# A change to a kernel

A Trainium2 kernel in raw Bass. Each change is traced through the code before it is run; then its result is given, and at the end why.

## The inputs

From the reference program:

~~~python
D_MODEL = 1024
BATCH = 1
SEQ = 512
DEPTH = 1
EPS = 1e-6
A_GROUPS = 8
A_GROUP_DIM = D_MODEL // A_GROUPS
A_WIDTH = A_GROUPS * A_GROUP_DIM
CHUNK = 128
B_HEADS = 8
B_HEAD_DIM = D_MODEL // 16
B_V_DIM = 2 * B_HEAD_DIM
QK_WIDTH = B_HEADS * 2 * B_HEAD_DIM
B_WIDTH = B_HEADS * B_V_DIM
Q_BLOCK = 128
IN_COLS = 2 * A_WIDTH + 2 * QK_WIDTH + B_WIDTH
N_GROUPS = 4
EXPERTS_PER_GROUP = 8
N_EXPERTS = N_GROUPS * EXPERTS_PER_GROUP
TOP_K = 2
D_EXPERT = D_MODEL // 4
MOE_BLOCK = 128
CHUNK_2 = 64
SB_BLOCK = 128
DN_HEADS = 4
DN_DK = 128
DN_DV = 128
DN_CONV = 4
SB_HEADS = 8
SB_DH = 64
DN_WIDTH = DN_HEADS * DN_DV
SB_WIDTH = SB_HEADS * SB_DH
N_BRANCH = 2
A_QKV1 = 2 * DN_HEADS * DN_DK + DN_WIDTH
A_Z1 = A_QKV1 + DN_WIDTH
A_B1 = A_Z1 + DN_HEADS
A_A1 = A_B1 + DN_HEADS
B_QKV1 = A_A1 + 3 * SB_WIDTH
B_Z1 = B_QKV1 + SB_WIDTH
G1 = B_Z1 + N_BRANCH * D_MODEL
PROJ_WIDTH = G1
_drawn_inputs = setup_inputs
def setup_inputs(seed=0):
    out = dict(first_inputs(seed))
    for name, value in second_inputs(seed + 1).items():
        if name != "x":
            out[name + "_2"] = value
    return out
def setup_inputs(seed=0):
    import zlib
    import numpy as np
    out = dict(_drawn_inputs(seed))
    spreads = {}
    factors = {'v_norm_g': 3.841,
     'b_s': 3.051,
     'q_norm_g': 4.395,
     'k_norm_g': 2.943,
     'lambda_k1': 5.281,
     'lambda_q2': 5.657,
     'sub_norm_g': 4.047,
     'b_gate': 3.865,
     'b_rg': 6.009,
     'b_re': 4.889,
     'norm_gain_2': 5.877,
     'b_gate_2': 8.0,
     'dn_out_gain_2': 8.0,
     'sb_q_gain_2': 8.0,
     'sb_k_gain_2': 8.0}
    for name, (base, spread) in spreads.items():
        noise = np.random.default_rng([zlib.crc32(name.encode()), seed]).standard_normal(out[name].shape)
        drawn = base * np.exp(spread * noise) if base else spread * noise
        out[name] = __import__('jax').numpy.asarray(drawn.astype(out[name].dtype))
    for name, factor in factors.items():
        out[name] = (out[name] * factor).astype(out[name].dtype)
    return out
~~~

## The kernel

This version passes the check below. Parts that the changes do not touch are left out, as marked.

~~~python
import collections
from contextlib import ExitStack
import concourse.bass as bass
import concourse.mybir as mybir
F32 = mybir.dt.float32
F32R = mybir.dt.float32r
I32 = mybir.dt.int32
U32 = mybir.dt.uint32
ALU = mybir.AluOpType
ACT = mybir.ActivationFunctionType
AX_X = mybir.AxisListType.X
MUL, ADD, SUB, MAX, MIN = ALU.mult, ALU.add, ALU.subtract, ALU.max, ALU.min
P = 128
BANKS = 8
BANK = 512
EPS = 1e-6
NEG = -1.0e30
class Signal:
    def __init__(self, sem, step=1):
        self.sem, self.step, self.count, self.at, self.counting = sem, step, 0, {}, True
    def mark(self, *event):
        self.count += self.step
        if event:
            assert self.counting or self.at[event] >= self.count, event
            if self.counting:
                self.at[event] = self.count
        return self.sem, self.step
    def also(self, *event):
        if self.counting:
            self.at[event] = self.count
    def now(self):
        return self.sem, self.count
    def __getitem__(self, event):
        event = event if isinstance(event, tuple) else (event,)
# ... lines 35 to 38 left out
    def wait_ge(self, sem, value):
        if value > self.past.get(sem.name, 0):
            self.past[sem.name] = value
            self.e.wait_ge(sem, value)
# ... lines 43 to 54 left out
class Banks:
    def __init__(self):
        self.of = {}
        self.begin()
    def begin(self):
        self.full, self.inside, self.before = collections.deque(range(BANKS)), [None] * BANKS, {}
    def take(self, key):
        b = self.full.popleft()
        self.before[key], self.inside[b], self.of[key] = self.inside[b], key, b
    def filled(self, key):
        self.full.append(self.of[key])
def build(nc, x, norm1_g, w_in, v_norm_g, w_s, b_s, q_norm_g, k_norm_g, lambda_q1, lambda_k1,
# ... lines 67 to 71 left out
    sb = lambda name, shape, dt=F32: ctx.enter_context(nc.sbuf_tensor(name, shape, dt))
    SEQ, D = x.shape[1], x.shape[2]
    NT = SEQ // P
    KD = D // P
    HB = 4
# ... lines 77 to 86 left out
    EXTRA = (SEQ * TOPK) // (CAP + 1)
# ... lines 88 to 90 left out
    DH, DK = a_log_2.shape[1], 128
# ... lines 92 to 94 left out
    LEVELS = 6
    NB = 2 * DH
    N16 = NT * DH
# ... lines 98 to 104 stand in the diff
    raw = sb("raw", [P, NR, UNIT])
    whi = sb("whi", [P, NS, UNIT], F32R)
    wlo = sb("wlo", [P, NS, UNIT], F32R)
    hthi = sb("hthi", [P, KD, SEQ], F32R)
    htlo = sb("htlo", [P, KD, SEQ], F32R)
    with nc.sbuf_tensor("y_plain", [P, 2, KD, SEQ], F32) as y_plain:
        pass
    yhi = sb("yhi", [P, KD, SEQ], F32R)
    ylo = sb("ylo", [P, KD, SEQ], F32R)
    m_all = sb("merged", [P, KD * SEQ])
    W = sb("work", [P, 4, UNIT])
    T = sb("scratch", [P, 5632])
# ... lines 117 to 122 left out
    PS = ctx.enter_context(nc.psum_tensor("PS", [P, BANKS, BANK], F32))
# ... lines 124 to 154 left out
    def column(name, ap, n):
        at = v_at[0]
# ... lines 157 to 159 left out
    for name, ap, n in (
# ... lines 161 to 167 left out
        at = column(name, ap, n)
        column_loads.append((vrows[at:at + n, :], ap))
    for name, g in (("q1", q_norm_g), ("k1", k_norm_g), ("q2", sb_q_gain_2), ("k2", sb_k_gain_2)):
        at = column(name, g, 1)
        for half in range(2):
            column_loads.append((vrows[at:at + 1, 64 * half:64 * half + 64], g))
    assert v_at[0] <= P
    g1, gv, bg, g2, g3, bg2 = (columns[n] for n in ("g1", "gv", "bg", "g2", "g3", "bg2"))
# ... lines 176 to 200 left out
    ba, dta = small(NT, NB), small(2 * DH)
# ... lines 202 to 209 left out
    xv = x.rearrange("b (i p) d -> p (b i) d", p=P)
    xs = W[:, 0:2, :].rearrange("p a n -> p (a n)").rearrange("p (i d) -> p i d", i=NT)
    xw = W[:, 2:4, :].rearrange("p a n -> p (a n)").rearrange("p (i d) -> p i d", i=NT)
# ... lines 213 to 219 stand in the diff
    def matrix(name, src, rows_, c0):
        unit[name] = len(units), rows_ // BANK
# ... lines 222 to 224 left out
    def expert_up(n):
        unit["up", n] = len(units), 2
        for kh in range(2):
            units.append([
                (lambda a, j=j: a.rearrange("p (j k f) -> p j k f", j=2, k=HB)[:, j],
                 w[0, n].rearrange("(p k) f -> p k f", k=KD)[:, HB * kh:HB * kh + HB, :])
# ... lines 231 to 243 left out
    for half in range(2):
# ... lines 245 to 292 left out
    def split_place(j):
# ... lines 294 to 296 left out
        if s == NS + 2:
            return tuple(a[:, HB:2 * HB, :].rearrange("p k n -> p (k n)") for a in (yhi, ylo))
        at = slice(HB * (s - NS), HB * (s - NS) + HB)
        return tuple(a[:, at, :].rearrange("p k n -> p (k n)") for a in (hthi, htlo))
# ... lines 301 to 317 stand in the diff
        return PS[:, bank.of[key] if not pe.counting else 0, :]
    def emptied(key):
        done = ("out", *(key or ()))
        return ve[done] if done in ve.at else ac[done] if done in ac.at else (pe.sem, 0)
# ... lines 322 to 328 left out
    dist, dist_i = T[:, 0:BANK], W[:, 3, 0:BANK].bitcast(I32)
# ... lines 330 to 334 left out
    qT = W[:, 1, :].rearrange("p (c n) -> p c n", c=HB)
    kT = W[:, 2, :].rearrange("p (c n) -> p c n", c=HB)
# ... lines 337 to 342 stand in the diff
    iot_i, toki = SI[:, 0:CAP], SI[:, 64:64 + NT]
    slot_i = SI[:, 72:72 + 2 * NT]
# ... lines 345 to 366 left out
    NAT = tiles(W[:, 0:3, :].rearrange("p a n -> p (a n)"))
# ... lines 368 to 370 left out
    bat = T[0:NB, 3584:3584 + SEQ]
# ... lines 372 to 375 left out
    places += [y_plain[:, a, n, :] for a in range(2) for n in range(KD)]
    places = [heads(a) for a in places]
    S, vn = places.pop(0), places.pop(0)
    sets = [places[12:24], places[0:12]]
# ... lines 380 to 386 stand in the diff
    sq_out = T[:, 0:UNIT]
    tmp2 = T[:, UNIT:UNIT + 2 * BANK].rearrange("p (u n) -> p u n", u=2)
# ... lines 389 to 393 left out
    widths = [SEQ - P * j for j in range(NT)]
    offs = [sum(widths[:j]) for j in range(NT)]
    SPW = sum(widths)
# ... lines 397 to 402 left out
    def tensor(e):
        on = Waits(e)
        def fresh(*key):
            bank.take(key)
            on.wait_ge(*emptied(bank.before[key]))
            return PS[:, bank.of[key], :]
# ... lines 409 to 411 left out
        def passes(o, lh, ll, rh, rl, start, stop):
            e.matmul(o, lh, rh, start=start, stop=False)
            e.matmul(o, lh, rl, start=False, stop=False)
            return e.matmul(o, ll, rh, start=False, stop=stop)
        def normalise(tag):
            on.wait_ge(*po["ident"])
            on.wait_ge(*ve[tag, "xs"])
            for k in range(KD):
                ps = fresh(tag, k)
# ... lines 421 to 423 left out
                bank.filled((tag, k))
                if tag == "n2" and k:
                    router(k - 1)
        def router(k):
            on.wait_ge(*wr_got["all"])
            on.wait_ge(*ve["out", "n2", k])
# ... lines 430 to 488 stand in the diff
            kt = n * HB
            for c in range(HB):
                cols = slice(c * P, c * P + P)
                ps = fresh(name, b, c)
                for kk in range(kt):
                    wh, wl = parts[kk // HB]
                    on.wait_ge(*ve["lo", j0 + kk // HB])
                    on.wait_ge(*ready)
                    m = passes(ps, hthi[:, kk, cols], htlo[:, kk, cols], wh[:, kk % HB, :], wl[:, kk % HB, :],
                               kk == 0, kk == kt - 1)
# ... lines 499 to 506 left out
        on.wait_ge(*vec_got["all"])
        on.wait_ge(*po["ident"])
        ps = fresh("vectors")
        e.transpose(ps[:, 0:P], vrows[:, :], ident).then_inc(*pe.mark("vectors"))
        bank.filled(("vectors",))
        normalise("n1")
        h_ready = ve["out", "n1", KD - 1]
# ... lines 514 to 549 left out
        def scores(b, n):
# ... lines 551 to 567 left out
        def times_v(b, n):
# ... lines 569 to 578 left out
            if i == NT - 1:
                bank.filled(("o", b, h))
        def finish(b, n):
# ... lines 582 to 584 left out
            ps = fresh("yb", b * 4 + h)
            on.wait_ge(*ve["out", "o", b, h])
            for i in range(NT):
# ... lines 588 to 600 stand in the diff
                on.wait_ge(*ve["lam"])
                e.matmul(ps[:, 0:1], ones[0:1, :], lam3[0:1, :], start=True, stop=True).then_inc(*pe.mark("nlam"))
                bank.filled(("nlam",))
                product("ua", 1, True, yhi, ylo, by_k=lambda k: ve["ya", k])
            product("k", half, False, hthi, htlo, h_ready)
            turn_block("q", half, W[:, 0, :], ve["q", half, "normed"])
# ... lines 607 to 612 stand in the diff
                next(beside, None)
                next(beside, None)
                if 0 <= n - 2 < STEPS:
                    turn_weights(half, n - 2)
# ... lines 617 to 629 stand in the diff
        normalise("n2")
        router(KD - 1)
        for i in range(NT):
            m = e.matmul(PS[0:NG + NE, bank.of["logits",], i * P:i * P + P], router_bias, ones[0:1, :], start=False,
                         stop=i == NT - 1)
        m.then_inc(*pe.mark("logits"))
        bank.filled(("logits",))
        ps = fresh("lg")
# ... lines 638 to 643 left out
        ps = fresh("rank")
        rp = ps[:, 0:(NT + 1) * NE].rearrange("p (i e) -> p i e", i=NT + 1)
        on.wait_ge(*ve["both"])
        on.wait_ge(*po["upper"])
# ... lines 648 to 653 left out
        ps = fresh("info")
# ... lines 655 to 675 left out
        def up(n):
            u, j0 = n % 2, unit["up", n][0]
            ps = fresh("up", n)
            for kh in range(2):
                j = j0 + kh
                wh, wl = (a.rearrange("p (j k f) -> p j k f", j=2, k=HB) for a in split_place(j))
                on.wait_ge(*ve["lo", j])
                on.wait_ge(*ve["tokens", n])
                for k in range(HB):
                    kk = kh * HB + k
# ... lines 686 to 690 left out
        def down(n):
            u, j = n % 2, unit["down", n][0]
            wh, wl = (a.rearrange("p (k n) -> p k n", k=2) for a in split_place(j))
            for half in range(2):
                bank.take(("down", n, half))
            for half in range(2):
                cols, key = slice(half * BANK, half * BANK + BANK), ("down", n, half)
# ... lines 698 to 722 left out
        with e.If(v):
            more = Waits(e)
            for j in range(EXTRA):
# ... lines 726 to 741 left out
                for half in range(2):
                    cols = slice(half * BANK, half * BANK + BANK)
# ... lines 744 to 748 left out
        h_ready = ve["out", "n3", KD - 1]
# ... lines 750 to 762 left out
        ps = fresh("ba")
# ... lines 764 to 768 left out
        ps = fresh("dta")
# ... lines 770 to 773 left out
        ps = fresh("bat")
# ... lines 775 to 781 left out
        ps = fresh("sums")
# ... lines 783 to 883 left out
        chains, beside = [chain(0), chain(1)], beside_steps()
# ... lines 885 to 889 left out
        for _ in beside:
# ... lines 891 to 899 left out
        def product_around(name, b, hi, lo, ready, early):
            j0, n = unit[name, b]
            for c in range(HB):
                bank.take((name, b, c))
            for kh in range(2):
                j = j0 + kh
                wh, wl = halves(j)
                for c in range(HB):
                    key = name, b, c
# ... lines 909 to 912 left out
                    for k in range(HB):
                        kk, cols = kh * HB + k, slice(c * P, c * P + P)
# ... lines 915 to 989 left out
    def vector(e):
        on = Waits(e)
        tt, ts, stt = e.tensor_tensor, e.tensor_scalar, e.scalar_tensor_tensor
# ... lines 993 to 998 left out
        def split():
            j = next_unit[0]
            next_unit[0] += 1
            hi, lo = split_place(j)
            on.wait_ge(*ac["hi", j])
            tt(lo, raw_place(j), as_f32(hi), SUB).then_inc(*ve.mark("lo", j))
# ... lines 1005 to 1009 left out
        def inverse_root(tag, n):
            v, _, y, h = (rms_tmp[:, i * 32:i * 32 + n] for i in range(4))
# ... lines 1012 to 1019 left out
        def normalise(tag, gains, before=()):
# ... lines 1021 to 1048 left out
        e.tensor_copy(vcols, inside("vectors")[:, 0:P]).then_inc(*ve.mark("out", "vectors"))
# ... lines 1050 to 1101 left out
            e.tensor_copy(dist, dist_i).then_inc(*ve.mark("dist"))
        def scores(b, n):
# ... lines 1104 to 1132 left out
        def normalise_head(b, n):
# ... lines 1134 to 1141 left out
            if b * 4 + h:
                on.wait_ge(*pe["yb", b * 4 + h - 1])
            tt(tiles(ON), tiles(inside("o", b, h)), bc(r, [P, NT, P]), MUL).then_inc(*ve.mark("out", "o", b, h))
        def finish(b, n):
            h, i = steps[n]
            if i < NT - 1:
                return
            hh = b * 4 + h
            on.wait_ge(*ac["yb hi", hh])
# ... lines 1151 to 1168 stand in the diff
                gains_and_distances()
                split()
                split()
            split()
            split()
            group_norm("k", half, f"k{half}", W[:, 3, :], SQ, HD)
# ... lines 1175 to 1180 stand in the diff
                next(beside, None)
                next(beside, None)
# ... lines 1183 to 1189 stand in the diff
                    finish(half, n - 5)
# ... lines 1191 to 1197 stand in the diff
            for b in range(2):
                for _ in range(halves):
                    split()
                for c in range(HB):
# ... lines 1202 to 1208 stand in the diff
                    tt(mg[:, k, :], mg[:, k, :], tmp, ADD).then_inc(*ve.mark(event, "sum", k))
                    if c:
# ... lines 1211 to 1221 stand in the diff
            split()
            for c in range(HB):
                cols = slice(b * BANK, b * BANK + BANK)
                on.wait_ge(*pe["wo", b, c])
                on.wait_ge(*xw_got["all"])
                tt(x1[:, c, cols], inside("wo", b, c), xw[:, c, cols], ADD).then_inc(*ve.mark("out", "wo", b, c))
# ... lines 1228 to 1234 left out
        on.wait_ge(*po["count"])
# ... lines 1236 to 1301 left out
        cur, step = 0, 1
        while step < NE:
# ... lines 1304 to 1306 left out
            cur, step = 1 - cur, 2 * step
# ... lines 1308 to 1350 left out
        for n in range(2):
            of = slice(n * NT, (n + 1) * NT)
# ... lines 1353 to 1392 left out
        for _ in range(LENT_SPLIT):
# ... lines 1394 to 1415 left out
        with e.If(v):
            more = Waits(e)
            for j in range(EXTRA):
# ... lines 1419 to 1430 left out
                for half in range(2):
                    cols = slice(half * BANK, half * BANK + BANK)
# ... lines 1433 to 1505 left out
        for n in range(2):
            part, tag = NAT[:, :, n * NH:(n + 1) * NH], f"len{n}"
# ... lines 1508 to 1635 left out
        chains, beside = [chain(0), chain(1)], beside_steps()
# ... lines 1637 to 1641 left out
        for _ in beside:
# ... lines 1643 to 1679 left out
        def stick_out(pair):
            on.wait_ge(*pe["yb2", pair])
            tt(OUT_, inside("yb2", pair), ZB[:, pair, :], MUL).then_inc(*ve.mark("out", "yb2", pair))
            on.wait_ge(*ac["yb2 hi", pair])
            tt(ylo[:, 4 + pair, :], OUT_, as_f32(yhi[:, 4 + pair, :]), SUB).then_inc(*ve.mark("yb2", pair))
# ... lines 1685 to 1696 left out
        for b in range(2):
            split()
            for c in range(HB):
# ... lines 1700 to 1702 left out
                tt(mg[:, k, :], inside("u2a", b, c), gate[:, k, :], MUL).then_inc(*ve.mark("out", "u2a", b, c))
        ve.also("first merged")
# ... lines 1705 to 1711 stand in the diff
                    split()
            for c in range(HB):
                cols = slice(b * BANK, b * BANK + BANK)
                on.wait_ge(*pe["out", b, c])
                on.wait_ge(*x2_got["all"])
                tt(xw[:, c, cols], inside("out", b, c), xw[:, c, cols], ADD).then_inc(*ve.mark("result", b, c))
                ve.also("out", "out", b, c)
    def scalar(e):
        on = Waits(e)
# ... lines 1721 to 1723 left out
        def act(o, i, f, bias=0.0, scale=1.0, accum_out=None):
            need = {ACT.Exp: "natural_log_exp_and_others", ACT.Ln: "natural_log_exp_and_others",
                    ACT.Sigmoid: "sigmoid_and_others"}.get(f)
            if need and need != table[0]:
                table[0] = need
                e.preload_act_table_set(need)
            if accum_out is None:
                return e.activation(o, i, f, bias=bias, scale=scale)
            return e.activation(o, i, f, bias=bias, scale=scale, accum_out=accum_out)
        def split():
            j = next_unit[0]
            next_unit[0] += 1
            hi, _ = split_place(j)
            on.wait_ge(*raw_got[raw_slot[j]][j])
            if split_prior[j] is not None:
                on.wait_ge(*pe["unit", split_prior[j]])
            if split_slot[j] >= NS and split_prior[j] is None:
                on.wait_ge(*pe["info"])
            act(hi, raw_place(j), ACT.Copy).then_inc(*ac.mark("hi", j))
        def root(tag, n):
            v, l, y, _ = (rms_tmp[:, i * 32:i * 32 + n] for i in range(4))
# ... lines 1745 to 1748 left out
        def normalise(tag, gains, ready, before=()):
# ... lines 1750 to 1816 left out
        def turn_weights(b, n):
# ... lines 1818 to 1822 left out
            act(AT[:, n % 2, 0:w], inside("weights", b, n)[:, 0:w], ACT.Copy).then_inc(
# ... lines 1824 to 1840 left out
        def finish(b, n):
            h, i = steps[n]
            if i < NT - 1:
                return
            hh = b * 4 + h
# ... lines 1846 to 1872 stand in the diff
            if half:
                free = [pe["yb", 3], ve["weights", 0, STEPS - 1], pe["times v", 0, STEPS - 1],
                        pe["weights", 0, STEPS - 1], ve["out", "yb", 3]]
            else:
# ... lines 1877 to 1882 stand in the diff
                    split()
                    for c in range(HB):
                        on.wait_ge(*pe["ua", b, c])
                        act(mg[:, b * HB + c, :], inside("ua", b, c), ACT.Copy).then_inc(*ac.mark("out", "ua", b, c))
# ... lines 1887 to 1889 left out
            natural_block("k", half, W[:, 3, :], SQ, [ve["q", half, "normed"], ve["dist"], po["dist"]])
            root(f"k{half}", 32)
            split()
            split()
# ... lines 1894 to 1899 stand in the diff
                if 0 <= n - 2 < STEPS:
                    turn_weights(half, n - 2)
# ... lines 1902 to 1908 stand in the diff
                    finish(half, n - 5)
# ... lines 1910 to 1921 stand in the diff
                    split()
                for c in range(HB):
                    k = b * HB + c
                    on.wait_ge(*ve[event, "sum", k])
                    on.wait_ge(*free)
                    act(hthi[:, k, :], mg[:, k, :], ACT.Copy).then_inc(*ac.mark(event, "hi", k))
        merge_second(2, "merged", pe["gb", 1, HB - 1])
# ... lines 1929 to 1936 left out
        def bring(n):
# ... lines 1938 to 1940 left out
            act(GHI[:, n % 2], HF, ACT.Copy).then_inc(*ac.mark("tokens hi", n))
        def hand_over(n):
            on.wait_ge(*pe["hidden", n])
            act(HHI[:, n % 2], inside("hidden", n)[:, 0:2 * CAP].rearrange("p (k n) -> p k n", k=2),
                ACT.Copy).then_inc(*ac.mark("hidden hi", n))
# ... lines 1946 to 1950 left out
        def down(n):
# ... lines 1952 to 1954 left out
            for half in range(2):
                cols = slice(half * BANK, half * BANK + BANK)
# ... lines 1957 to 1962 left out
        for _ in range(LENT_SPLIT):
# ... lines 1964 to 2038 left out
        act(ab, ab, ACT.Ln, bias=1.0).then_inc(*ac.mark())
# ... lines 2040 to 2098 left out
        def beside_steps():
            before = None
            for name in ("qb", "kb"):
                dst = tiles(beside_nat[name])
                for c in range(HB):
# ... lines 2104 to 2111 left out
                    before = "sums", name, c
# ... lines 2113 to 2122 left out
        chains, beside = [chain(0), chain(1)], beside_steps()
# ... lines 2124 to 2128 left out
        for _ in beside:
# ... lines 2130 to 2142 left out
        def stick_softplus(h, j):
# ... lines 2144 to 2151 left out
            act(l, l, ACT.Ln, bias=1.0).then_inc(*ac.mark("softplus", h, j))
# ... lines 2153 to 2161 left out
        for h in range(SBH + 1):
            for j in backward:
# ... lines 2164 to 2167 left out
                if j == NT - 2 and h and (h - 1) % 2:
# ... lines 2169 to 2172 left out
                    act(OUT_, inside("stick out", pair), ACT.Copy).then_inc(*ac.mark("out", "stick out", pair))
                if j == 0 and h and h % 2 == 0:
                    pair = (h - 1) // 2
                    on.wait_ge(*ve["out", "yb2", pair])
                    act(yhi[:, 4 + pair, :], OUT_, ACT.Copy).then_inc(*ac.mark("yb2 hi", pair))
        gates("g2a", bg2, 0, [pe["stick values", SBH - 1], pe["yb2", 3]])
# ... lines 2179 to 2185 stand in the diff
    def gpsimd(e):
        on = Waits(e)
        def settle():
            on.wait_ge(*po.now())
        e.memset(ident, 0.0).then_inc(*po.mark())
        settle()
        e.affine_select(out=ident, in_=ident, compare_op=ALU.not_equal, fill=1.0, base=0, pattern=[[-1, P]],
                        channel_multiplier=1).then_inc(*po.mark("ident"))
        settle()
        e.memset(ones, 1.0).then_inc(*po.mark("ones"))
        settle()
        e.affine_select(out=upper, in_=ones, compare_op=ALU.is_gt, fill=0.0, base=0, pattern=[[1, P]],
                        channel_multiplier=-1).then_inc(*po.mark("upper"))
        on.wait_ge(*ws_got["all"])
        e.affine_select(out=wsn, in_=wsn, compare_op=ALU.is_ge, fill=0.0, base=0, pattern=[[0, G_A], [-1, P]],
                        channel_multiplier=1).then_inc(*po.mark("spatial"))
        e.memset(zrows, 0.0).then_inc(*po.mark())
        settle()
        for n in range(8):
            e.dma_start(y_dram[NE * CAP:, :].rearrange("(n p) d -> n p d", n=8)[n], zrows).then_inc(*yz_put.mark())
        yz_put.also("all")
# ... lines 2207 to 2209 left out
        e.iota(dist_i, pattern=[[1, BANK]], base=-(SEQ - P), channel_multiplier=-1).then_inc(*po.mark("iota"))
        on.wait_ge(*ve["dist"])
        e.affine_select(out=dist, in_=dist, compare_op=ALU.is_ge, fill=NEG, base=SEQ - P, pattern=[[-1, BANK]],
# ... lines 2213 to 2222 stand in the diff
            on.wait_ge(*xn_put["all"])
            if n > 2:
                on.wait_ge(*pe["bring", n - 3])
            e.indirect_dma_start(out=XG[:, u, :], out_offset=None, in_=xn_dram,
                                 in_offset=bass.IndirectOffsetOnAxis(ap=idx[:, n:n + 1], axis=0)).then_inc(
                *xg_got[u].mark(n))
# ... lines 2229 to 2234 left out
        on.wait_ge(*pe["unit", TWO - 1])
        on.wait_ge(*yo_put[0][NE - 2])
        on.wait_ge(*yo_put[1][NE - 1])
        v = e.value_load(ov_ids[0:1, EXTRA:EXTRA + 1], min_val=0, max_val=EXTRA)
        with e.If(v):
            more = Waits(e)
            for j in range(EXTRA):
                if j:
                    more.wait_ge(*ov_y[j - 1])
                e.indirect_dma_start(out=oxg, out_offset=None, in_=xn_dram,
                                     in_offset=bass.IndirectOffsetOnAxis(ap=idx[:, NE + j:NE + j + 1], axis=0)
                                     ).then_inc(*ov_xg.mark(j))
            more.wait_ge(*ov_y[EXTRA - 1])
        for i in range(NT):
            for n in range(2):
                e.indirect_dma_start(out=YG[:, i, n, :], out_offset=None, in_=y_dram,
                                     in_offset=bass.IndirectOffsetOnAxis(ap=slot_u[:, n * NT + i:n * NT + i + 1],
                                                                         axis=0)).then_inc(*y_got[i].mark(n))
        on.wait_ge(*ve["out", "n3", KD - 1])
        ii, jj = T[:, 0:P].bitcast(I32), T[:, P:2 * P].bitcast(I32)
        e.iota(ii, pattern=[[1, P]], base=0, channel_multiplier=0).then_inc(*po.mark())
        e.iota(jj, pattern=[[0, P]], base=0, channel_multiplier=1).then_inc(*po.mark("distance"))
    def sync(e):
        on = Waits(e)
        def load(j):
            if raw_prior[j] is not None and raw_prior[j] < LATE <= j and raw_slot[j]:
                on.wait_ge(*pe["turned", "kb" if raw_slot[j] == 2 else "qb", 0, HB - 1])
            elif raw_prior[j] is not None:
                on.wait_ge(*ve["lo", raw_prior[j]])
# ... lines 2264 to 2266 left out
            for place, src in units[j]:
                e.dma_start(place(raw_place(j)), src).then_inc(*raw_got[raw_slot[j]].mark(j))
        for i in range(NT):
            e.dma_start(m_all[:, i * D:(i + 1) * D], xv[:, i, :]).then_inc(*x_got[i].mark(i))
        on.wait_ge(*ve["rows"])
        for place, src in column_loads + row_loads:
            e.dma_start(place, src).then_inc(*vec_got.mark())
        vec_got.also("all")
        e.dma_start(wba, W_IN2[:, B_A:B_A + NB].rearrange("(k p) n -> p k n", p=P)).then_inc(*ba_got.mark("all"))
        for j in range(NR + NS):
            load(j)
        e.dma_start(wsn, w_s[0].rearrange("g t s -> t g s")).then_inc(*ws_got.mark())
# ... lines 2279 to 2296 stand in the diff
        on.wait_ge(*ve["n2", "xs"])
        e.dma_start(xn_dram.rearrange("(i p) d -> p i d", p=P), xs).then_inc(*xn_put.mark("all"))
# ... lines 2299 to 2302 left out
        on.wait_ge(*pe["unit", TWO - 1])
        on.wait_ge(*yo_put[0][NE - 2])
        on.wait_ge(*yo_put[1][NE - 1])
        on.wait_ge(*yz_put["all"])
        v = e.value_load(ov_ids[0:1, EXTRA:EXTRA + 1], min_val=0, max_val=EXTRA)
        with e.If(v):
            more = Waits(e)
            for j in range(EXTRA):
# ... lines 2311 to 2317 left out
                more.wait_ge(*ov_ve["down", j, 1])
                e.dma_start(y_dram[(NE + j) * CAP:(NE + j + 1) * CAP, :], oxg).then_inc(*ov_y.mark(j))
            more.wait_ge(*ov_y[EXTRA - 1])
        on.wait_ge(*ve["x2", NT - 1])
# ... lines 2322 to 2330 left out
        for b in range(2):
            for c in range(HB):
                cols = slice(b * BANK, b * BANK + BANK)
# ... lines 2334 to 2342 left out
    with nc.Block() as block:
        @block.sync
        def _(e):
            sync(e)
        @block.tensor
        def _(e):
            tensor(e)
        @block.vector
        def _(e):
            vector(e)
        @block.scalar
        def _(e):
            scalar(e)
        @block.gpsimd
        def _(e):
# ... lines 2358 to 2364 left out
def kernel(**inputs):
# ... lines 2366 to 2370 left out
    for name in INPUTS:
        a = np.ascontiguousarray(inputs[name])
        arrays[f"in_{name}"] = a
        args.append(nc.dram_tensor(f"in_{name}", a.shape, mybir.dt.from_np(a.dtype),
                                   kind="ExternalInput").ap())
# ... lines 2376 to 2380 left out
~~~

## The check

Each version is built for the chip and then run in the instruction-level simulator with its race detector on. The run must end, and the outputs must be finite and agree with the reference within bounds. A version can fail by a data race, a semaphore race, a deadlock, NaN or inf, wrong values, a read of memory that it has not written, or a refusal by the build. The simulator fills memory that was never written with NaN and refuses most reads of bytes that still belong to an earlier tile.

## Change 1, to the kernel above

~~~diff
--- before.py
+++ after.py
@@ -98,7 +98,7 @@
     NH = DH * DK
     xn_dram = nc.dram_tensor("xn_scratch", [SEQ, D], F32, kind="Internal").ap()
     y_dram = nc.dram_tensor("y_scratch", [SLOTS, D], F32, kind="Internal").ap()
-    gate_dram = nc.dram_tensor("gate_scratch", [2, KD, P, SEQ], F32, kind="Internal").ap()
+    gate_dram = nc.dram_tensor("gate_scratch", [KD, P, SEQ], F32, kind="Internal").ap()
     x2_dram = nc.dram_tensor("x2_scratch", [SEQ, D], F32, kind="Internal").ap()
     NR, NS = 3, 2
     LENT_RAW, LENT_SPLIT = 2, 3
@@ -213,7 +213,8 @@
     x1 = m_all[:, :].rearrange("p (i d) -> p i d", i=NT)
     mg = m_all[:, :].rearrange("p (k n) -> p k n", k=KD)
     gate = W[:, 0:2, :].rearrange("p a n -> p (a n)").rearrange("p (k n) -> p k n", k=KD)
-    gate_a = W[:, 2:4, :].rearrange("p a n -> p (a n)").rearrange("p (k n) -> p k n", k=KD)
+    gate_a = [y_plain[:, k // HB, HB + k % HB, :] for k in range(KD)]
+    gate_b = W[:, 1:3, :].rearrange("p a n -> p (a n)").rearrange("p (k n) -> p k n", k=KD)
     h2t = W[:, 2:4, :].rearrange("p a n -> p (a n)").rearrange("p (k n) -> p k n", k=KD)
     merge_tmp = T[:, 4608:4608 + 2 * BANK].rearrange("p (a n) -> p a n", a=2)
     units, unit = [], {}
@@ -301,17 +302,18 @@
     pe, ve, ac, po = (Signal(sem(f"{n}_done")) for n in ("tensor", "vector", "scalar", "pool"))
     landing = lambda name: Signal(sem(f"{name}_landed"), 16)
     x_got = [landing(f"x_tile{i}") for i in range(NT)]
-    vec_got, ba_got, ws_got, yz_put, wr_got, gate_got, xw_got, xn_put, x2_put, x2_got, out_put = (
-        landing(n) for n in ("vectors", "ba", "spatial", "zeros", "router", "gate", "xw", "xn", "x2", "x2w", "out"))
+    vec_got, ba_got, ws_got, yz_put, wr_got, xw_got, xn_put, x2_put, x2_got, out_put = (
+        landing(n) for n in ("vectors", "ba", "spatial", "zeros", "router", "xw", "xn", "x2", "x2w", "out"))
     raw_got = [landing(f"raw{s}") for s in range(NR + LENT_RAW)]
     gate_put = [landing(f"gate_out{i}") for i in range(2)]
+    gate_got = [landing(f"gate_in{b}") for b in range(2)]
     xg_got = [landing(f"tokens{i}") for i in range(3)]
     yo_put = [landing(f"expert_out{i}") for i in range(2)]
     y_got = [landing(f"y_tile{i}") for i in range(NT)]
     ov_pe, ov_ve, ov_ac = (Signal(sem(f"over_{n}")) for n in ("tensor", "vector", "scalar"))
     ov_xg, ov_w, ov_y = (landing(f"over_{n}") for n in ("tokens", "weights", "rows"))
-    signals = [pe, ve, ac, po, *x_got, vec_got, ba_got, ws_got, yz_put, wr_got, gate_got, xw_got, xn_put, x2_put,
-               x2_got, out_put, *raw_got, *gate_put, *xg_got, *yo_put, *y_got, ov_pe, ov_ve, ov_ac, ov_xg, ov_w,
+    signals = [pe, ve, ac, po, *x_got, vec_got, ba_got, ws_got, yz_put, wr_got, xw_got, xn_put, x2_put,
+               x2_got, out_put, *raw_got, *gate_put, *gate_got, *xg_got, *yo_put, *y_got, ov_pe, ov_ve, ov_ac, ov_xg, ov_w,
                ov_y]
     bank = Banks()
     def inside(*key):
@@ -337,6 +339,9 @@
     vN = tiles(W[:, 0, :])
     steps = [(h, i) for h in range(4) for i in range(NT)]
     STEPS = len(steps)
+    AHEAD = 2
+    SPLITS = (18, 34, 50, 66)
+    GATED = 2 * KD * HB
     wr = T[:, 0:KD * (NG + NE)].rearrange("p (k n) -> p k n", k=KD)
     lgt = W[0:NG + NE, 3, 0:SEQ]
     lg = tmp_(NT, NG + NE)
@@ -380,7 +385,6 @@
     beside_sq = places[24].rearrange("p h n -> p (h n)")
     beside_nat = {"qb": raw[:, 1, :], "kb": raw[:, 2, :]}
     PAUSE = 5
-    GAP = 6
     spread = lambda a, i: bc(by_tile(a, i), [P, DH, DK])
     each = lambda a: a.unsqueeze(1).broadcast_to([P, DH, P])
     O = NAT[:, :, 2 * NH:3 * NH]
@@ -430,59 +434,42 @@
             e.matmul(PS[0:NG + NE, bank.of["logits",], :], wr[:, k, :], h2t[:, k, :], start=k == 0, stop=False)
         def halves(j):
             return (a.rearrange("p (k n) -> p k n", k=HB) for a in split_place(j))
-        def product(name, b, turned, hi, lo, ready=None, by_k=None):
+        def part(name, b, kh, turned, hi, lo, ready=None, by_k=None):
             j0, n = unit[name, b]
-            kt = n * HB
+            j, last = j0 + kh, kh == n - 1
+            wh, wl = halves(j)
             for c in range(HB):
-                bank.take((name, b, c))
-            for kh in range(n):
-                j = j0 + kh
-                wh, wl = halves(j)
-                for c in range(HB):
-                    cols, key = slice(c * P, c * P + P), (name, b, c)
-                    ps = PS[:, bank.of[key], :]
-                    for k in range(HB):
-                        kk = kh * HB + k
-                        if k == 0:
-                            on.wait_ge(*ve["lo", j])
-                            if ready:
-                                on.wait_ge(*ready)
-                            if kh == 0:
-                                on.wait_ge(*emptied(bank.before[key]))
-                        if by_k:
-                            on.wait_ge(*by_k(kk))
-                        if turned:
-                            m = passes(ps, wh[:, k, cols], wl[:, k, cols], hi[:, kk, :], lo[:, kk, :],
-                                       kk == 0, kk == kt - 1)
-                        else:
-                            m = passes(ps, hi[:, kk, cols], lo[:, kk, cols], wh[:, k, :], wl[:, k, :],
-                                       kk == 0, kk == kt - 1)
-                    if kh == n - 1:
+                cols, key = slice(c * P, c * P + P), (name, b, c)
+                if kh == 0:
+                    bank.take(key)
+                ps = PS[:, bank.of[key], :]
+                for k in range(HB):
+                    kk = kh * HB + k
+                    on.wait_ge(*ve["lo", j])
+                    if ready:
+                        on.wait_ge(*ready)
+                    if kh == 0 and k == 0:
+                        on.wait_ge(*emptied(bank.before[key]))
+                    if by_k:
+                        on.wait_ge(*by_k(kk))
+                    if turned:
+                        m = passes(ps, wh[:, k, cols], wl[:, k, cols], hi[:, kk, :], lo[:, kk, :],
+                                   kk == 0, kk == n * HB - 1)
+                    else:
+                        m = passes(ps, hi[:, kk, cols], lo[:, kk, cols], wh[:, k, :], wl[:, k, :],
+                                   kk == 0, kk == n * HB - 1)
+                    if k == HB - 1 and last:
                         m.then_inc(*pe.mark(*key))
                         bank.filled(key)
-                    elif c == HB - 1:
+                        if c == HB - 1:
+                            pe.also("unit", j)
+                    elif k == HB - 1 and c == HB - 1:
                         m.then_inc(*pe.mark("unit", j))
-            pe.also("unit", j)
-        def product_in_steps(name, b, ready):
-            j0, n = unit[name, b]
-            parts = [tuple(halves(j0 + kh)) for kh in range(n)]
-            kt = n * HB
-            for c in range(HB):
-                cols = slice(c * P, c * P + P)
-                ps = fresh(name, b, c)
-                for kk in range(kt):
-                    wh, wl = parts[kk // HB]
-                    on.wait_ge(*ve["lo", j0 + kk // HB])
-                    on.wait_ge(*ready)
-                    m = passes(ps, wh[:, kk % HB, cols], wl[:, kk % HB, cols], hthi[:, kk, :], htlo[:, kk, :],
-                               kk == 0, kk == kt - 1)
-                    if kk < kt - 1:
-                        yield
-                m.then_inc(*pe.mark(name, b, c))
-                bank.filled((name, b, c))
-                yield
-            for kh in range(n):
-                pe.also("unit", j0 + kh)
+                    yield
+        def product(name, b, turned, hi, lo, ready=None, by_k=None, first=0):
+            for kh in range(first, unit[name, b][1]):
+                for _ in part(name, b, kh, turned, hi, lo, ready, by_k):
+                    pass
         def natural_in_steps(name, b, ready):
             j0, n = unit[name, b]
             parts = [tuple(halves(j0 + kh)) for kh in range(n)]
@@ -588,13 +575,17 @@
                 m = turn(ps[:, i * P:i * P + P], ON[:, i * P:i * P + P])
             m.then_inc(*pe.mark("yb", b * 4 + h))
             bank.filled(("yb", b * 4 + h))
+        yb_ready = lambda k: ve["out", "yb", k]
         def beside_attention(half):
             for b in range(2):
-                yield from product_in_steps(("ga", "gb")[half], b, h_ready)
-                for _ in range(GAP):
-                    yield
+                for kh in range(2):
+                    yield from part(("ga", "gb")[half], b, kh, True, hthi, htlo, h_ready)
+            if half == 0:
+                yield from part("q", 1, 0, False, hthi, htlo, h_ready)
+            else:
+                yield from part("ub", 0, 0, True, yhi, ylo, by_k=yb_ready)
         for half in range(2):
-            product("q", half, False, hthi, htlo, h_ready)
+            product("q", half, False, hthi, htlo, h_ready, first=half)
             if half == 0:
                 product("ua", 0, True, yhi, ylo, by_k=lambda k: ve["ya", k])
                 ps = fresh("nlam")
@@ -607,6 +598,8 @@
             product("v", half, False, hthi, htlo, h_ready)
             turn_block("k", half, W[:, 3, :], ve["k", half, "normed"])
             beside = beside_attention(half)
+            for _ in range(AHEAD):
+                next(beside)
             for n in range(STEPS + 5):
                 if n < STEPS:
                     scores(half, n)
@@ -617,13 +610,14 @@
                 next(beside, None)
                 if 0 <= n - 3 < STEPS:
                     times_v(half, n - 3)
-                next(beside, None)
+                if n < STEPS:
+                    next(beside, None)
                 if 0 <= n - 5 < STEPS:
                     finish(half, n - 5)
             for _ in beside:
                 pass
         for b in range(2):
-            product("ub", b, True, yhi, ylo, by_k=lambda k: ve["out", "yb", k])
+            product("ub", b, True, yhi, ylo, by_k=yb_ready, first=1 - b)
         for b in range(2):
             product("wo", b, False, hthi, htlo, by_k=lambda k: ve["merged", k])
         fresh("logits")
@@ -1151,18 +1145,19 @@
             stt(ylo[:, hh, :], inside("yb", hh), sg8, as_f32(yhi[:, hh, :]), MUL, SUB).then_inc(
                 *ve.mark("out", "yb", hh))
         def beside_attention(half):
-            for b in range(2):
-                for c in range(HB):
-                    for kk in range(KD):
-                        yield
-                for step in range(GAP):
-                    if step in (0, 2):
-                        split()
-                    yield
+            for step in range(GATED + KD * 2):
+                if step in SPLITS:
+                    split()
+                yield
         for half in range(2):
             split()
             split()
             group_norm("q", half, f"q{half}", W[:, 0, :], SQ, HD)
+            if half:
+                for k in range(KD):
+                    on.wait_ge(*ac["gate a", k])
+                    tt(mg[:, k, :], mg[:, k, :], gate_a[k], MUL).then_inc(*ve.mark())
+                ve.also("first merged 1")
             if half == 0:
                 split()
                 split()
@@ -1175,6 +1170,8 @@
             split()
             split()
             beside = beside_attention(half)
+            for _ in range(AHEAD):
+                next(beside)
             for n in range(STEPS + 5):
                 if n < STEPS:
                     scores(half, n)
@@ -1183,7 +1180,8 @@
                 if 0 <= n - 3 < STEPS:
                     normalise_head(half, n - 3)
                 next(beside, None)
-                next(beside, None)
+                if n < STEPS:
+                    next(beside, None)
                 if 0 <= n - 1 < STEPS:
                     combine(half, n - 1)
                 if 0 <= n - 5 < STEPS:
@@ -1191,7 +1189,7 @@
             for _ in beside:
                 pass
         ve.also("attention")
-        def merge_second(name, halves, event):
+        def merge_second(name, halves, event, gate):
             def low_part(k):
                 on.wait_ge(*ac[event, "hi", k])
                 tt(htlo[:, k, :], mg[:, k, :], as_f32(hthi[:, k, :]), SUB).then_inc(*ve.mark(event, k))
@@ -1202,7 +1200,7 @@
                     k = b * HB + c
                     tmp = merge_tmp[:, k % 2, :]
                     on.wait_ge(*pe[name, b, c])
-                    on.wait_ge(*ac[event, "gate"])
+                    on.wait_ge(*ac[event, "gate", k])
                     settle()
                     tt(tmp, inside(name, b, c), gate[:, k, :], MUL).then_inc(*ve.mark("out", name, b, c))
                     settle()
@@ -1211,11 +1209,7 @@
                         low_part(k - 1)
                     if c == HB - 1:
                         low_part(k)
-        for k in range(KD):
-            on.wait_ge(*ac["gate a", k])
-            tt(mg[:, k, :], mg[:, k, :], gate_a[:, k, :], MUL).then_inc(*ve.mark())
-        ve.also("first merged 1")
-        merge_second("ub", 2, "merged")
+        merge_second("ub", 2, "merged", gate_b)
         ve.also("merge end")
         for b in range(2):
             split()
@@ -1705,7 +1699,7 @@
         for b in range(2):
             split()
             split()
-        merge_second("u2b", 1, "merged2")
+        merge_second("u2b", 1, "merged2", gate)
         for b in range(2):
             for _ in range(2):
                 if next_unit[0] < UNITS:
@@ -1846,27 +1840,27 @@
             on.wait_ge(*pe["yb", hh])
             on.wait_ge(*ve["gains"])
             on.wait_ge(*pe["ua", 1, HB - 1])
+            if b:
+                on.wait_ge(*ve["first merged 1"])
             act(yhi[:, hh, :], inside("yb", hh), ACT.Copy, scale=sg8).then_inc(*ac.mark("yb hi", hh))
-        def gate_chunk(half, b, c):
-            name, k = ("ga", "gb")[half], b * HB + c
+        def gate_chunk(half, k):
+            name, b, c = ("ga", "gb")[half], k // HB, k % HB
             on.wait_ge(*pe[name, b, c])
-            if half or k > 1:
-                on.wait_ge(*gate_put[k % 2][half * KD + k - 2])
-            else:
-                on.wait_ge(*ve["dist"])
-                on.wait_ge(*yz_put["all"])
+            if half == 0:
+                on.wait_ge(*pe["ua", 1, HB - 1])
+                act(gate_a[k], inside(name, b, c), ACT.Copy).then_inc(*ac.mark("out", name, b, c))
+                return
+            if k > 1:
+                on.wait_ge(*gate_put[k % 2][k - 2])
             act(merge_tmp[:, k % 2, :], inside(name, b, c), ACT.Copy).then_inc(*ac.mark("out", name, b, c))
         def beside_attention(half):
-            for b in range(2):
-                for c in range(HB):
-                    for kk in range(KD - 1):
-                        yield
-                    gate_chunk(half, b, c)
-                    yield
-                for step in range(GAP):
-                    if step in (0, 2):
-                        split()
-                    yield
+            for step in range(GATED + KD * 2):
+                if step in SPLITS:
+                    split()
+                at = step % (KD * HB) - HB * HB
+                if step < GATED and at >= 0 and at % HB == HB - 1:
+                    gate_chunk(half, step // (KD * HB) * HB + at // HB)
+                yield
         for half in range(2):
             split()
             split()
@@ -1877,6 +1871,9 @@
                 free = [pe["z", G_A - 1], ve["out", "z", G_A - 1]]
             natural_block("q", half, W[:, 0, :], SQ, free)
             root(f"q{half}", 32)
+            if half:
+                for k in range(KD):
+                    act(gate_a[k], gate_a[k], ACT.Sigmoid, bias=bg[:, k:k + 1]).then_inc(*ac.mark("gate a", k))
             if half == 0:
                 for b in range(2):
                     split()
@@ -1894,6 +1891,8 @@
             turn_block("k", half, W[:, 2, :], columns["k1"], [])
             natural_block("v", half, W[:, 0, :], None, [pe["turned", "q", half, HB - 1]])
             beside = beside_attention(half)
+            for _ in range(AHEAD):
+                next(beside)
             for n in range(STEPS + 5):
                 next(beside, None)
                 next(beside, None)
@@ -1902,7 +1901,8 @@
                 next(beside, None)
                 if 0 <= n - 3 < STEPS:
                     normalise_head(half, n - 3)
-                next(beside, None)
+                if n < STEPS:
+                    next(beside, None)
                 if 0 <= n - 1 < STEPS:
                     exponentials(half, n - 1)
                 if 0 <= n - 5 < STEPS:
@@ -1910,12 +1910,10 @@
             for _ in beside:
                 pass
         ac.also("attention")
-        on.wait_ge(*gate_got["all"])
         for k in range(KD):
-            act(gate_a[:, k, :], gate_a[:, k, :], ACT.Sigmoid, bias=bg[:, k:k + 1]).then_inc(*ac.mark("gate a", k))
-        for k in range(KD):
-            act(gate[:, k, :], gate[:, k, :], ACT.Sigmoid, bias=bg[:, KD + k:KD + k + 1]).then_inc(*ac.mark())
-        ac.also("merged", "gate")
+            on.wait_ge(*gate_got[k // HB][k // HB])
+            act(gate_b[:, k, :], gate_b[:, k, :], ACT.Sigmoid, bias=bg[:, KD + k:KD + k + 1]).then_inc(
+                *ac.mark("merged", "gate", k))
         def merge_second(halves, event, free):
             for b in range(2):
                 for _ in range(halves):
@@ -2179,7 +2177,8 @@
         for b in range(2):
             split()
         gates("g2b", bg2, KD, [ve["first merged"]])
-        ac.also("merged2", "gate")
+        for k in range(KD):
+            ac.also("merged2", "gate", k)
         merge_second(1, "merged2", pe["g2b", 1, HB - 1])
         split()
         split()
@@ -2213,10 +2212,9 @@
                         channel_multiplier=1).then_inc(*po.mark("dist"))
         e.iota(iot_i, pattern=[[1, CAP]], base=0, channel_multiplier=0).then_inc(*po.mark("count"))
         e.iota(toki, pattern=[[P, NT]], base=0, channel_multiplier=1).then_inc(*po.mark("tokens"))
-        for half, name in enumerate(("ga", "gb")):
-            for k in range(KD):
-                on.wait_ge(*ac["out", name, k // HB, k % HB])
-                e.dma_start(gate_dram[half, k], merge_tmp[:, k % 2, :]).then_inc(*gate_put[k % 2].mark(half * KD + k))
+        for k in range(KD):
+            on.wait_ge(*ac["out", "gb", k // HB, k % HB])
+            e.dma_start(gate_dram[k], merge_tmp[:, k % 2, :]).then_inc(*gate_put[k % 2].mark(k))
         def gather(n):
             u = n % 3
             on.wait_ge(*ve["idx"])
@@ -2279,18 +2277,20 @@
         e.dma_start(bsrow, b_s[0:1].rearrange("o g t -> o (g t)")).then_inc(*ws_got.mark("all"))
         for j in range(NR + NS, unit["ub", 0][0] + NR):
             load(j)
+        on.wait_ge(*pe["scores", 1, STEPS - 1, 1])
+        for b in range(2):
+            on.wait_ge(*gate_put[0][HB * b + 2])
+            on.wait_ge(*gate_put[1][HB * b + 3])
+            e.dma_start(gate_b[:, HB * b:HB * b + HB, :], gate_dram[HB * b:HB * b + HB].rearrange(
+                "k p n -> p k n")).then_inc(*gate_got[b].mark(b))
         on.wait_ge(*ve["attention"])
         on.wait_ge(*pe["yb", 7])
         e.dma_start(wr[:, :, 0:NG], w_rg[0].rearrange("(k p) n -> p k n", p=P)).then_inc(*wr_got.mark())
         e.dma_start(wr[:, :, NG:], w_re[0].rearrange("(k p) n -> p k n", p=P)).then_inc(*wr_got.mark("all"))
-        on.wait_ge(*gate_put[0][2 * KD - 2])
-        on.wait_ge(*gate_put[1][2 * KD - 1])
-        e.dma_start(gate_a, gate_dram[0].rearrange("k p n -> p k n")).then_inc(*gate_got.mark("first"))
-        e.dma_start(gate, gate_dram[1].rearrange("k p n -> p k n")).then_inc(*gate_got.mark("all"))
         first_out = unit["wo", 0][0]
         for j in range(unit["ub", 0][0] + NR, first_out + NR):
             load(j)
-        on.wait_ge(*ve["first merged 1"])
+        on.wait_ge(*ve["merged", "sum", KD - 1])
         e.dma_start(xw, xv).then_inc(*xw_got.mark("all"))
         for j in range(first_out + NR, MOE + NS + NR):
             load(j)
~~~

### Trace

1. Hunks in order.
- `gate_dram` loses its half axis.
- `gate_a` moves to `y_plain[:, k // HB, HB + k % HB, :]`; `gate_b` becomes `W[:, 1:3]`.
- `gate_got` becomes two semaphores.
- `AHEAD`, `SPLITS` and `GATED` are added; `GAP` goes.
- Tensor: `part` replaces both product forms, and pieces of `q` 1 and `ub` 0 run beside attention.
- Vector: split positions move, the gate A multiply moves into half 1, and `merge_second` takes a gate.
- Scalar: `gate_chunk` writes `gate_a` in half 0 and `merge_tmp` in half 1; its waits on `ve["dist"]` and `yz_put["all"]` go. `finish` gains a wait on `first merged 1`.
- Pool: only gate B is stored.
- Sync: the gate B loads move before the end of attention, and the `xw` load waits for the last sum.

2. Step counts. In `part` the `yield` is inside the `k` loop: 4 × 4 = 16 per part. Four gate parts give 64 = `GATED` (2·8·4), and the extra part gives 16 = `KD * 2`. Total is 80 on all three engines. Calls: 2 ahead, 16 × 4, then 5 × 3, giving 81. The generator is exhausted.

3. Do the splits arrive in time? Two are made before the loop, for gate units 0 and 1. Step 18 refills the slot whose unit finished at tensor step 15, and tensor step 32 needs it. Step 34 follows unit 1 (step 31) and serves step 48. Step 50 serves step 64. Step 66 serves the second `q` or `ub` half, run after attention. No cycle shows.

4. Can the bank deque run out? Gate B0 takes banks at steps 0, 4, 8, 12 and returns them at 19, 23, 27, 31, so four are held. Attention holds one `o` accumulation, and apparently one score bank or one transpose bank at a time; the score takes are left out. That leaves room within 8. `gate_chunk` runs at scalar steps 19, 23, 27, 31 because `at` is 3, 7, 11, 15, matching the tensor completions. For `q` 1, `first=half` resumes at kh 1; for `ub`, `first=1 - b` gives 1 then 0. Each group still has one start and one stop.

5. Does `gate_a` collide with live `yhi`/`ylo` data? k 0..3 are heads 4..7 of `yhi`, k 4..7 are heads 4..7 of `ylo`. `ua` reads both, and half 0 waits on `pe["ua", 1, HB - 1]`. Half 0 finishes write heads 0..3 only. In half 1 the `yhi` write waits on `ve["first merged 1"]`, and the vector write of `ylo` waits on `ac["yb hi", hh]` behind that. The early `ub` part reads kk 0..3 only. Closed.

6. Does `gate_b` overwrite live q and k? Sync waits on `pe["scores", 1, STEPS - 1, 1]`, the last score product's mark by its name, and queued matmuls complete in order per the Trainium skill's page on TensorE. The marking line is left out. `xw` reuses `W[:, 2]` only after `ve["merged", "sum", KD - 1]`, which follows every gate multiply.

7. Are the gate B transfers ordered? For b = 0, sync waits for k = 2 and 3 (value 32 each); scalar chunks 2 and 3 had waited for k = 0 and 1. For b = 1 it waits for k = 6 and 7 (64 each). A later store cannot fill an earlier wait, since scalar waits for k - 2 before the new chunk.

8. Can vector's first merge write of `merge_tmp[:, 0]` overtake the DMA of k = 6? `ac["merged", "gate", 0]` only needs `gate_got[0]`, which needs k = 2 and 3. But `merge_second` first splits two units, `ub0 + 2` and `ub0 + 3`. The early load range ends before `ub0 + 3`; that load follows sync's waits for k = 6 and 7. Vector's split waits for scalar's, which waits for the raw data. This closes by a side path.

9. The removed waits. Formerly the first two writes of `merge_tmp` waited:
`on.wait_ge(*ve["dist"])` and `on.wait_ge(*yz_put["all"])`.
`yz_put` counts the eight pool DMAs that read `zrows`. The scalar write touches only `merge_tmp` and a bank, so the wait on those DMAs had a purpose only if `zrows` shares the tail of `T`, columns 4608 to 5631, which is 1024 words, one row of `D`. The line declaring `zrows` is left out.

10. What now orders those reads before half 1? For k = 0 and 1, `if k > 1` is false, so the writes wait only on `pe["gb", 0, c]`. That chain reaches matmuls, splits and attention, none of which shows a wait on `yz_put`. Scalar does wait on `po["dist"]`, and pool issued the zero DMAs before it. The Trainium skill's DMA page says only the full semaphore increment shows a transfer is done, so pool's later marks do not cover the reads. Gate A stores, whose first chunk carried the wait, are gone, and half 1 chunks formerly inherited it.

11. Could another line restore the wait? The printed later `yz_put` wait is in sync, before the overflow stores, long after. Pool lines 2207 to 2209 are left out and might hold one; the old scalar wait would then have been redundant, since scalar already waits on `po["dist"]`. `ve["dist"]` is still met in the `k` natural block. So the dropped zeros wait has no printed replacement.

12. Remaining places. `gate_got[k // HB][k // HB]` matches `mark(b)`. `merged2` gets per-k events through `also`. Sigmoid of `gate_a` re-reads scalar's own output after `natural_block` and `root`, whose waits are partly left out.

13. Weighing. Schedule, banks, aliasing and gate transfers close. The open fault is the half 1 write of `merge_tmp` against the DMA reads of `zrows`, unordered on the printed lines though long past in time. A detector that follows semaphores would be expected to report a data race, subject to the hidden placement of `zrows` and the three hidden pool lines.

Verdict before the run: it fails with a data race (chance of passing: 45 in 100).

### Result

The version failed with a data race.

~~~text
RaceCondition: Single-core race (core 0)
WRITE(scratch) without proper synchronization with prior op READ(scratch) that updates zeros_landed to 128, but this WRITE only waited on zeros_landed >= 0. The prior op is SDMA packets on SWDGE queue 0 (qPoolDynamic) engines 0,1,2,3,4,5,6,7,8,9,10,11,12,13,14 (#7 on engine 0).
Prior Instruction I-13206 :  PL DMACopy out=[dt.float32@y_scratch_set+2957312:[[1024, 120], [1, 1024]]] in=[dt.float32@scratch_set+4608:[[5632, 120], [1, 1024]]] queue=qPoolDynamic mode=Copy oob_is_err=True cce_op=AluOpType.bypass single_packet=False ant_dge_precooked=False  update:S[zeros_landed]+=16
Current Instruction I-11571 : ACT Activation wait:S[tensor_done]>=191 out=[dt.float32@scratch_set+4608:[[5632, 128], [1, 512]]] in=[dt.float32@PS_set+1024:[[4096, 128], [1, 512]], 0, 1, 0] func=ActivationFunctionType.Copy  update:S[scalar_done]++1
~~~

## Trying a fix

Steps 9 to 11 already found this fault. The message places zrows at scratch column 4608. The reported activation waits only for tensor_done >= 191 and zeros_landed >= 0, instead of 128, the total of eight zero stores. Chunks 0 and 1 of half 1 need that count.

~~~diff
--- before.py
+++ after.py
@@ -1853,4 +1853,6 @@
             if k > 1:
                 on.wait_ge(*gate_put[k % 2][k - 2])
+            else:
+                on.wait_ge(*yz_put["all"])
             act(merge_tmp[:, k % 2, :], inside(name, b, c), ACT.Copy).then_inc(*ac.mark("out", name, b, c))
         def beside_attention(half):
~~~

The wait for 128 puts all eight reads of zrows before the first write of either half of merge_tmp, and later writers follow scalar. Pool issues the zero stores without waiting for attention, so no cycle is added. The old wait on dist is not needed: dist lies in columns 0 to 511 and half 0 already waits for it. The remaining risk is a second race hidden by this one, likely around gate_b in W[:, 1:3] or gate_a in y_plain. Chance of passing: 77 in 100.

The patched version passed the check.

The run confirms that the wait ends the reported race and that no second fault appears in the check; the patched version was not run on a chip. The patch cures the fault. It holds back only scalar's first half 1 write of `merge_tmp` until the zero stores land, and keeps the rest of the change; of the two waits that the change dropped it brings back one, now in half 1. For k = 1 the wait adds nothing, since `Waits` skips a count already waited for. No other printed place needs mending.

## Why change 1 failed

The rule that decides the case is in the Trainium skill's DMA page: of a transfer's semaphore values only the full completion increment shows that it is done, so an engine that overwrites its source must be ordered after the transfer, as by a wait for that count. Before the change, gate A's first two chunks carried the wait on `yz_put["all"]`, and gate B's chunks came after them on scalar. A chip has no such order either, so gate values could reach the zero rows of `y_dram`. The DMAs are issued far earlier, so actual harm is unclear.

The trace in hindsight. The verdict was right. Steps 9 and 10 decided it: the removed `yz_put` wait, and the k = 0 and 1 branch left with only the product's wait. Both hold.

Recounted: 80 yields against 2 + 64 + 15 = 81 calls; gate chunks at steps 19, 23, 27 and 31 of the gate B0 parts; `gate_put` values 32 and 64; columns 4608 to 5631.

Step 9 rested on the left-out `zrows` line; the message's offset and width settle it. Step 11 left three Pool lines open; the message shows that nothing there ordered this write. Steps 4, 6 and 12 also leaned on left-out lines. The patched version's run reported no fault in them.

To carry over. When a producer's first writes to a scratch buffer move to another place or phase, list the waits that stood in the removed branch, and check that the writes are still ordered after each earlier DMA reader of those bytes, as by a wait for its full completion count, directly or through an engine that the writer waits for.
